# A change to a kernel

A Trainium2 kernel in raw Bass. Each change is traced through the code before it is run; then its result is given, and at the end why.

## The inputs

From the reference program:

~~~python
D_MODEL = 2048
BATCH = 1
SEQ = 256
DEPTH = 1
PLE_DIM = 256
A_HEADS = 16
A_KV_GROUPS = 4
A_REP = A_HEADS // A_KV_GROUPS
HEAD_DIM = 64
A_WIDTH = A_HEADS * HEAD_DIM
A_KV_WIDTH = A_KV_GROUPS * HEAD_DIM
CMP_LEN = 32
CMP_STRIDE = 16
CMP_RATIO = CMP_LEN // CMP_STRIDE
SEL_BLOCK = 64
SEL_TOP_N = 16
WINDOW = 512
Q_BLOCK = 128
FORCE_BONUS = 1000.0
B_WIDTH = D_MODEL // 2
B_GROUPS = 8
B_GROUP_DIM = B_WIDTH // B_GROUPS
B_CHUNK = 128
N_BRANCHES = 2
NEG = -1e30
EPS = 1e-6
IN_SPLITS = [A_WIDTH,
             6 * A_KV_WIDTH,
             3 * A_HEADS,
             A_WIDTH,
             2 * B_WIDTH,
             B_WIDTH,
             N_BRANCHES * D_MODEL]
IN_WIDTH = int(sum(IN_SPLITS))
SPLIT_IDX = [int(c) for c in np.cumsum(IN_SPLITS)[:-1]]
DEPTH_2 = 2
N_META = 16
GRID_W = 64
EPS_2 = 1e-5
N_EVEN = (DEPTH_2 + 1) // 2
N_ODD = DEPTH_2 // 2
SSD_HEAD_DIM = 64
SSD_WIDTH = D_MODEL
SSD_HEADS = SSD_WIDTH // SSD_HEAD_DIM
SSD_GROUPS = 8
SSD_STATE = 128
def setup_inputs(seed=0):
    out = dict(first_inputs(seed))
    for name, value in second_inputs(seed + 1).items():
        if name != "x":
            out[name + "_2"] = value
    return out
def setup_inputs(seed=0):
    import zlib
    import numpy as np
    out = dict(_drawn_inputs(seed))
    spreads = {}
    factors = {'cmp_pe_k': 8.0,
     'cmp_w1_k': 3.673,
     'cmp_w2_k': 3.627,
     'cmp_pe_v': 5.703,
     'ln_v_g': 7.526,
     'ln_v_b': 8.0,
     'sgu_b': 4.974,
     'e_norm_g_2': 3.155,
     'e_conv_b_2': 3.18,
     'e_ssd_norm_g_2': 4.87,
     'e_dw_b_2': 7.323,
     'e_ln_g_2': 8.0,
     'e_ln_b_2': 8.0,
     'o_norm_g_2': 8.0,
     'o_rpb_2': 8.0,
     'final_norm_g_2': 22.166,
     'e_D_2': 37.911}
    for name, (base, spread) in spreads.items():
        noise = np.random.default_rng([zlib.crc32(name.encode()), seed]).standard_normal(out[name].shape)
        drawn = base * np.exp(spread * noise) if base else spread * noise
        out[name] = __import__('jax').numpy.asarray(drawn.astype(out[name].dtype))
    for name, factor in factors.items():
        out[name] = (out[name] * factor).astype(out[name].dtype)
    return out
~~~

## The kernel

This version passes the check below. Parts that the changes do not touch are left out, as marked.

~~~python
from contextlib import ExitStack
import concourse.bass as bass
from concourse import mybir
F = mybir.dt.float32
R = mybir.dt.float32r
ALU = mybir.AluOpType
ACT = mybir.ActivationFunctionType
AX = mybir.AxisListType
ds = bass.ds
P = 128
D = 2048
DT = D // P
S1 = 256
META = 16
T2 = S1 + META
# ... lines 16 to 18 left out
HEADS, GROUPS = 16, 4
# ... lines 20 to 23 left out
BW = 1024
BG = 8
EPS1 = 1e-6
SH, SG, SN = 32, 8, 128
K5, K31 = 5, 31
EPS2 = 1e-5
# ... lines 30 to 40 left out
(R_NORM, R_FINAL, R_ENORM, R_SSD, R_ONORM, R_FNORM, R_LNG, R_LNB, R_DWB, R_LNV) = range(10)
R_DW = 10
R_CW = R_DW + K31
R_CB = R_CW + 2 * K5
R_META = R_CB + 2
NROW = R_META + META
CH = 2048
# ... lines 48 to 57 left out
        self.name, self.its, self.chunks, self.pairs, self.c0, self.p0 = name, its, chunks, pairs, c0, p0
        self.end = c0 + chunks
        self.ppi = pairs // its if its else pairs
ST = {}
_c = _p = 0
for _n, _i, _k, _q in _STREAMS:
    ST[_n] = Stream(_n, _i, _k, _q, _c, _p)
    _c += _k
    _p += _q
CHUNKS = _c
# ... lines 68 to 74 stand in the diff
for _n, _k in _SPLITS:
    SPL[_n] = (_g, _k)
    _g += _k
LO_ENGINE = {"gg": "pool", "xs": "pool", "bc": "pool", "z2": "pool"}
# ... lines 79 to 91 left out
    def do(self, ins):
        ins.then_inc(self.sem, 1)
        self.n += 1
    def sync(self, back=0):
        self.eng.wait_ge(self.sem, self.n - back)
def build(nc, A, out):
    with ExitStack() as ctx:
# ... lines 99 to 101 left out
        def S(name):
            if name not in sems:
                sems[name] = ctx.enter_context(nc.semaphore(name))
            return sems[name]
        raw = [sb(f"raw{i}", [P, CH]) for i in range(RING)]
        whi = [sb(f"whi{i}", [P, CH], R) for i in range(2)]
        wlo = [sb(f"wlo{i}", [P, CH], R) for i in range(2)]
        MH = sb("op_hi", [P, DT, T2], R)
        ML = sb("op_lo", [P, DT, T2], R)
        RES = sb("residual", [P, DT, T2])
        PC = sb("param_cols", [P, DT, NROW])
        ident = sb("ident", [P, P])
        ones = sb("ones", [P, P])
        triF = sb("tri_f", [P, P])
        triB = sb("tri_b", [P, P])
        rstd = sb("rstd", [P, T2])
        ms = sb("ms", [P, T2])
        slopes = sb("slopes", [P, HEADS])
        nslopes = sb("nslopes", [P, HEADS])
# ... lines 121 to 125 left out
        ps = ctx.enter_context(nc.psum_tensor("ps", [P, 8, 512], F))
        def ar(off, *dims):
            n = 1
            for d in dims:
                n *= d
            assert off + n <= AN, (off, dims)
            v = arena[:, off:off + n]
            if len(dims) == 1:
                return v
            names = "abcd"[:len(dims)]
            kw = {names[i]: dims[i] for i in range(len(dims))}
            return v.rearrange(f"p ({' '.join(names)}) -> p {' '.join(names)}", **kw)
        SQX = ar(16724, 2, 4, T2)
# ... lines 139 to 165 left out
        ZA = ar(13440, 8, S1)
        UV = ar(15488, 16, S1)
        Vv = ar(17536, 8, S1)
        ZB = ar(7168, 8, S1)
# ... lines 170 to 175 left out
        GA = ar(2048, 16, S1)
        GB = ar(9216, 16, S1)
        PLEb = ar(15488, 16, S1)
# ... lines 179 to 184 stand in the diff
        XS = ar(4352, DT, T2)
        ZB2 = ar(8704, DT, T2)
# ... lines 187 to 200 left out
        dtN = sb("dt_nat", [P, 3, 2 * SH])
        cN = sb("cum_nat", [P, 3, 2 * SH])
        sp = [ar(15240 + 192 * i, 3, 2 * SH) for i in range(6)]
        aN = ar(15240 + 192 * 6, 3, 2 * SH)
        alog = ar(15240 + 192 * 7, 2 * SH)
        dtb = ar(15240 + 192 * 7 + 64, 2 * SH)
        CF = ar(13056 + 4352, 2, T2)
        TMP = ar(16724, 2, 2, T2)
        CS = ar(20080, T2)
        SQZ = ar(17812, 3, 2, T2)
        YRS = ar(19444, T2)
# ... lines 212 to 249 left out
        hi_ready, half_done = S("hi_ready"), S("half_done")
        lo_sem = {"dve": S("lo_dve"), "pool": S("lo_pool")}
        acc_free = S("acc_free")
        src_ready, mh_ready, ml_ready = S("src_ready"), S("mh_ready"), S("ml_ready")
# ... lines 254 to 261 left out
        def lo_wait(eng, c, n):
            who, count = LO[2 * c + n]
            eng.wait_ge(lo_sem[who], count)
# ... lines 265 to 321 left out
        def multiply(pe, s, i, n, NT, off=0, tile0=0, need=None):
# ... lines 323 to 328 left out
            lo_wait(pe, c, n)
            for k in range(8):
                t = tile0 + 8 * (i % cpp) + k
                if need is not None and n == 0 and j == 0:
                    g0, groups = SPL[need]
                    per = 8 * cpp // groups
                    if (t - tile0) % per == 0:
                        pe.wait_ge(ml_ready, g0 + (t - tile0) // per + 1)
                wh = hi8[c % 2][:, k, n * P:(n + 1) * P]
                wl = lo8[c % 2][:, k, n * P:(n + 1) * P]
                xh, xl = MH[:, t, off:off + NT], ML[:, t, off:off + NT]
                o = ps[:, b + n, 0:NT]
                nc.tensor.matmul(o, wh, xh, start=(i % cpp == 0 and k == 0), stop=False)
                nc.tensor.matmul(o, wh, xl, start=False, stop=False)
                mm = nc.tensor.matmul(o, wl, xh, start=False, stop=(i % cpp == cpp - 1 and k == 7))
            mm.then_inc(half_done, 1)
        def stream_pe(pe, name, NT=S1, off=0, tile0=0, need=None, lo=0, hi=None):
            s = ST[name]
# ... lines 347 to 352 stand in the diff
            pe.wait_ge(acc_free, s.p0 - 1)
            for h in range(2):
                lo_wait(pe, c, h)
            wh = whi[c % 2][:, 0:DT * n].rearrange("p (t n) -> p t n", t=DT)
            wl = wlo[c % 2][:, 0:DT * n].rearrange("p (t n) -> p t n", t=DT)
            for i, (tok, m) in enumerate(toks):
                o = ps[0:m, 2 * (s.p0 % 2), n * i:n * i + n]
                for t in range(DT):
                    xh, xl = MH[:, t, tok:tok + m], ML[:, t, tok:tok + m]
                    nc.tensor.matmul(o, xh, wh[:, t, :], start=(t == 0), stop=False)
                    nc.tensor.matmul(o, xl, wh[:, t, :], start=False, stop=False)
                    mm = nc.tensor.matmul(o, xh, wl[:, t, :], start=False, stop=(t == DT - 1))
            mm.then_inc(half_done, 2)
        def pairof(par):
            return slice(2 * par, 2 * par + 2)
        def split_op_act(act, name, src, hi, per, free_at=0, only=None):
            g0, n = SPL[name]
            if free_at:
                act.wait_ge(half_done, 2 * free_at)
            for g in range(n) if only is None else [only]:
                act.wait_ge(src_ready, g0 + g + 1)
                nc.scalar.activation(hi(g), src(g), ACT.Copy).then_inc(mh_ready, 1)
        def split_op_dve(dve, name, src, hi, lo, g):
            g0, n = SPL[name]
            dve.wait_ge(mh_ready, g0 + g + 1)
            nc.vector.tensor_tensor(lo(g), src(g), hi(g).bitcast(F), ALU.subtract).then_inc(ml_ready, 1)
        def op(t, NT, n=4, tile0=0, off=0):
# ... lines 380 to 386 stand in the diff
                if by_group is not None:
                    act.wait_ge(by_group, g + 1)
                if e or g >= 2:
                    act.wait_ge(norm_sqfree, 4 * e + g - 1)
                nc.scalar.activation(SQX[:, g % 2, :, 0:NT], src(g), ACT.Square).then_inc(norm_sq, 1)
            act.wait_ge(norm_ms, e + 1)
            nc.scalar.activation(rstd[:, 0:NT], ms[:, 0:NT], ACT.Sqrt).then_inc(norm_rt, 1)
        def norm_pe(pe, name, NT, bank=4):
            e = NORM[name]
            for g in range(4):
                pe.wait_ge(norm_half, 4 * e + g + 1)
                for t in range(2):
                    mm = nc.tensor.matmul(ps[:, bank, 0:NT], ones[:, :], SQX[:, g % 2, t, 0:NT],
                                          start=(g == 0 and t == 0), stop=(g == 3 and t == 1))
                mm.then_inc(norm_sqfree, 1)
        def norm_dve(dve, v, name, NT, eps, bank=4, width=D):
            e = NORM[name]
            for g in range(4):
                dve.wait_ge(norm_sq, 4 * e + g + 1)
                nc.vector.tensor_tensor(SQX[:, g % 2, 0:2, 0:NT], SQX[:, g % 2, 0:2, 0:NT], SQX[:, g % 2, 2:4, 0:NT],
                                        ALU.add).then_inc(norm_half, 1)
            dve.wait_ge(norm_sqfree, 4 * e + 4)
            nc.vector.tensor_scalar(ms[:, 0:NT], ps[:, bank, 0:NT], 1.0 / width, eps, ALU.mult,
                                    ALU.add).then_inc(norm_ms, 1)
            dve.wait_ge(norm_rt, e + 1)
            v.do(nc.vector.reciprocal(rstd[:, 0:NT], rstd[:, 0:NT]))
            v.sync()
        def apply_dve(dve, v, name, src, row, NT, off=0, dst=None):
            g0, _ = SPL[name]
            at = (lambda g: SQX[:, g % 2, :, 0:NT]) if dst is None else dst
            for g in range(5):
                if g < 4:
                    if g >= 2 and dst is None:
                        dve.wait_ge(ml_ready, g0 + g - 1)
                    for t in range(4):
                        ins = nc.vector.scalar_tensor_tensor(
                            out=at(g)[:, t, :], in0=src(g)[:, t, :], scalar=PC[:, 4 * g + t, row:row + 1],
                            in1=rstd[:, 0:NT], op0=ALU.mult, op1=ALU.mult)
                    ins.then_inc(src_ready, 1)
                if g >= 1:
                    split_op_dve(dve, name, at, op(MH, NT), op(ML, NT), g - 1)
        sq_done, sq_used, sq_total = S("sq_done"), S("sq_used"), S("sq_total")
        def hi_scaled(act, name, src, row, g, free_at):
            g0, _ = SPL[name]
# ... lines 431 to 436 left out
        def lo_scaled(dve, name, src, row, g):
            g0, _ = SPL[name]
            dve.wait_ge(mh_ready, g0 + g + 1)
            for t in range(4 * g, 4 * g + 4):
                x = src(t)
                NT = x.shape[-1]
# ... lines 443 to 461 left out
        def _(sp_eng):
# ... lines 463 to 535 left out
        def _(pool):
            g = Steps(pool, S("pool_step"))
            def side(name):
                stream_side(pool, "pool", name)
# ... lines 540 to 545 left out
            g.do(nc.gpsimd.memset(ones[:, :], 1.0))
            g.sync()
            diag(ident, ALU.is_equal, 1)
            diag(triF, ALU.is_ge, 1)
            diag(triB, ALU.is_ge, -1)
# ... lines 551 to 558 stand in the diff
                g.sync()
                pool.sem_inc(S("w1_zeroed"), 1)
# ... lines 561 to 567 left out
            pool.wait_ge(ml_ready, sum(SPL["h1"]))
# ... lines 569 to 633 left out
        def _(act):
            a = Steps(act, S("act_step"))
            def side(name, evac=None, **kw):
                stream_side(act, "act", name, evac, **kw)
# ... lines 638 to 642 left out
            def copy_to(dst, fn, NT, scale=1.0):
                def evac(j, par):
                    nc.scalar.activation(tiles(dst, j), ps[:, pairof(par), 0:NT], fn,
                                         scale=scale).then_inc(acc_free, 1)
                return evac
            def via_tmp(fn, name, NT):
                def evac(j, par):
                    if TMPC[name] + j >= 2:
                        act.wait_ge(S("tmp_used"), TMPC[name] + j - 1)
                    nc.scalar.activation(TMP[:, par, :, 0:NT], ps[:, pairof(par), 0:NT], fn).then_inc(acc_free, 1)
                return evac
# ... lines 654 to 704 left out
            def zuz_to(j):
                t = 2 * j
                dst = ZA[:, t:t + 2] if t < 8 else UV[:, t - 8:t - 6] if t < 24 else ZB[:, t - 24:t - 22]
# ... lines 708 to 736 left out
            for m in range(mg.chunks):
# ... lines 738 to 741 left out
                if m % 2 == 1:
                    j = m // 2
                    pair_wait(act, mg, j)
                    dst = GA[:, 2 * j:2 * j + 2] if j < 8 else GB[:, 2 * j - 16:2 * j - 14]
                    nc.scalar.activation(dst, ps[:, pairof((mg.p0 + j) % 2), 0:S1],
                                         ACT.Copy if j < 8 else ACT.Sigmoid).then_inc(acc_free, 1)
# ... lines 748 to 753 left out
                if m == 3:
                    nc.scalar.activation(ZB, ZB, ACT.Silu).then_inc(S("zb_silu"), 1)
# ... lines 756 to 763 stand in the diff
                if m == 9:
                    for i in range(4):
                        act.wait_ge(S("vn_psum"), i + 1)
                        nc.scalar.activation(VN[:, i // 2, 4 * (i % 2):4 * (i % 2) + 4, :],
                                             ps[:, 4 + i, :].rearrange("p (a n) -> p a n", a=4), ACT.Copy).then_inc(S("vn_ready"), 1)
                if m == 17:
                    act.wait_ge(acc_free, mg.p0 + 8)
                    nc.scalar.activation(GA, GA, ACT.Sigmoid).then_inc(S("ga_sig"), 1)
            split_op_act(act, "p", lambda gg: pT, lambda gg: PH, 1, ST["merge"].end)
            s = ST["ple"]
            for i in range(2):
                for j in range(4 * i, 4 * i + 4):
                    act.wait_ge(S("ple_psum"), j + 1)
                    nc.scalar.activation(PLEb[:, 2 * j:2 * j + 2, :], ps[:, pairof((s.p0 + j) % 2), 0:S1], ACT.Copy).then_inc(acc_free, 1)
# ... lines 778 to 790 left out
            def x1_early(i):
                if i == 15:
                    for gq in range(2):
                        split_op_act(act, "x1", op(RES, S1, off=META), op(MH, S1), 4, ST["out1"].end - 1, only=gq)
            side("out1", pre=x1_early)
            for gq in range(2, 4):
# ... lines 797 to 819 stand in the diff
                x = XS[:, 2 * j:2 * j + 2, :]
                nc.scalar.activation(x, x, ACT.Silu).then_inc(S("xbc_ready"), 1)
# ... lines 822 to 828 left out
            def zb2_to(G):
                def evac(par):
                    dst = ZB2.rearrange("p (h i) n -> p i h n", h=2)[:, ds(G + 0, 1)].rearrange("p a h n -> p (a h) n")
                    nc.scalar.activation(dst, ps[:, pairof(par), 0:T2], ACT.Copy).then_inc(acc_free, 1)
                return evac
            for it in range(SG // 2):
                for gg in range(2):
# ... lines 836 to 838 left out
                    nc.scalar.activation(XST, XS[:, ds(G * 2 + 0, 2), :], ACT.Copy).then_inc(S("staged"), 1)
# ... lines 840 to 878 left out
                nc.scalar.dma_start(bias_dram[:, :, row, :], bass.AP(tab_dram.tensor, row * P + GRID - 1,
                                                                     [[7 * P, SH], [-1, GRID], [1, GRID]])).then_inc(S("bias_stored"), 16)
# ... lines 881 to 888 stand in the diff
                        act.wait_ge(norm_sqfree, 4 * cf + g - 1)
                        nc.scalar.activation(SQX[:, g % 2, :, :], op(GU, T2)(g), ACT.Square).then_inc(norm_sq, 1)
                if i == 5:
                    act.wait_ge(norm_ms, cf + 1)
                    nc.scalar.activation(rstd[:, :], ms[:, :], ACT.Sqrt).then_inc(norm_rt, 1)
# ... lines 894 to 921 left out
            def vo_copies(tq):
                for kt in range(3):
                    i = 3 * tq + kt
                    act.wait_ge(S("vo_psum"), i + 1)
                    n = P if kt < 2 else META
                    nc.scalar.activation(VO[0:n, kt, 512 * tq:512 * tq + 512], ps[0:n, 4 + i % 4, :],
# ... lines 928 to 935 stand in the diff
            kq, z3 = ST["kq"], ST["z3"]
            def soft_exp(U):
# ... lines 938 to 943 left out
            def pt_copies(U):
# ... lines 945 to 947 left out
                nc.scalar.activation(PT2[0:META], ps[0:META, 7, 0:S1].rearrange("p (e n) -> p e n", e=2), ACT.Copy).then_inc(S("n_pt"), 1)
# ... lines 949 to 978 left out
        def _(dve):
            v = Steps(dve, S("dve_step"))
            V = nc.vector
            def side(name, evac=None, **kw):
                stream_side(dve, "dve", name, evac, **kw)
# ... lines 984 to 986 left out
            def tl(j, base=0):
                return slice(base + 2 * j, base + 2 * j + 2)
            v.do(V.memset(small[:, :], 0.0))
            v.sync()
            for n in ("n_acc", "rows_used"):
                dve.sem_inc(S(n), SEED)
            halves(dve, "dve", 0)
            halves(dve, "dve", 1)
            for i in range(8):
                dve.wait_ge(S("xT_psum"), i + 1)
                V.tensor_copy(RES[:, 2 * i:2 * i + 2, META:T2],
                              ps[:, 4 + i % 4, :].rearrange("p (a n) -> p a n", a=2)).then_inc(S("xT_copied"), 1)
            for i in range(4):
                dve.wait_ge(S("pc_psum"), i + 1)
# ... lines 1001 to 1007 stand in the diff
                dve.wait_ge(S(f"w1_landed_{'kv'[j]}"), 96)
# ... lines 1009 to 1111 left out
            for m in range(mg.chunks):
                halves(dve, "dve", mg.c0 + m + 2)
                if m == 1:
                    for i in range(2):
                        dve.wait_ge(S("wst_psum"), i + 1)
                        V.tensor_tensor(WST[:, 4 * i:4 * i + 4, :], ps[:, 6 + i, :].rearrange("p (a n) -> p a n", a=4),
                                        triF[:, :].unsqueeze(1).to_broadcast([P, 4, P]), ALU.mult).then_inc(S("wst_ready"), 1)
                if m == 2:
                    dve.wait_ge(S("v_sum"), 1)
                    v.do(V.tensor_scalar(ms[:, 0:S1], ps[:, 4, 0:S1], 1.0 / BW, None, ALU.mult))
                    v.sync()
# ... lines 1123 to 1131 stand in the diff
                    for t in range(8):
                        v.do(V.scalar_tensor_tensor(out=Vv[:, t, :], in0=Vv[:, t, :], scalar=PC[:, t, R_LNV:R_LNV + 1],
                                                    in1=rstd[:, 0:S1], op0=ALU.mult, op1=ALU.mult))
# ... lines 1135 to 1138 left out
                if m == 8:
                    v.sync()
                    for t in range(8):
                        V.tensor_scalar(Vv[:, t, :], Vv[:, t, :], PC[:, 8 + t, R_LNV:R_LNV + 1], None, ALU.add).then_inc(S("v_normed"), 1)
# ... lines 1143 to 1192 left out
            def add_res(NT, off=0, name=None):
                def evac(j, par):
                    r = RES[:, tl(j), off:off + NT]
                    ins = V.tensor_tensor(r, r, ps[:, pairof(par), 0:NT], ALU.add).then_inc(acc_free, 1)
                return evac
            def out1(j, par):
                add_res(S1, META)(j, par)
                if j % 2 == 1:
                    dve.wait_ge(acc_free, ST["out1"].p0 + j + 1)
                    dve.sem_inc(src_ready, 1)
# ... lines 1203 to 1208 left out
            side("out1", out1, pre=x1_early)
            for gq in range(2, 4):
                x1_lo(gq)
            def ple_add(j, par):
                t = tl(j)
# ... lines 1214 to 1233 stand in the diff
                    dve.wait_ge(acc_free, s.p0 + j + 1)
                    d = dst[:, tl(j), 0:NT]
# ... lines 1236 to 1254 stand in the diff
                    if d == 0 and i:
                        V.memset(TRI[:, 0, i, 0:P * i], 0.0)
# ... lines 1257 to 1285 stand in the diff
                mid = K31 // 2
                def w(tap):
                    return PC[:, tile, R_DW + tap:R_DW + tap + 1]
# ... lines 1289 to 1296 left out
                for n in range(cuts[part], cuts[part + 1]):
                    d = taps[n] - mid
                    lo, hi = max(0, -d), T2 - max(0, d)
# ... lines 1300 to 1302 left out
                if part == 3:
                    v.sync()
                    v.do(V.scalar_tensor_tensor(out=x, in0=x, scalar=w(mid), in1=acc[0], op0=ALU.mult, op1=ALU.add))
                    v.sync()
                    v.do(V.scalar_tensor_tensor(out=x, in0=acc[1], scalar=PC[:, tile, R_DWB:R_DWB + 1], in1=x, op0=ALU.add, op1=ALU.add))
                    v.sync()
# ... lines 1309 to 1321 stand in the diff
                V.tensor_copy(CF[0:SH, d, :], ps[0:SH, 4 + d, 0:T2]).then_inc(S("cum_rows_ready"), 1)
            def conv5(name, half):
                def evac(j, par):
                    def col(k, c):
                        return PC[:, 2 * j + k, c:c + 1]
# ... lines 1327 to 1330 left out
                    for tap in (0, 1, 3, 4):
                        d = tap - 2
                        lo, hi = max(0, -d), T2 - max(0, d)
# ... lines 1334 to 1343 left out
            side("xs", conv5("xs", 0), extra=conv_tile(4))
# ... lines 1345 to 1418 left out
            def z2_times(j, par):
                times(XS, "z2", T2)(j, par)
                if j % 2 == 1:
                    dve.wait_ge(S("tmp_used"), TMPC["z2"] + j + 1)
                    dve.sem_inc(src_ready, 1)
# ... lines 1424 to 1433 left out
            ya_lo(3)
            v.sync()
# ... lines 1436 to 1443 stand in the diff
                V.tensor_tensor(YT, ps[:, pairof(par), 0:T2], YRS.unsqueeze(1).to_broadcast([P, 2, T2]), ALU.mult).then_inc(acc_free, 1)
                dve.wait_ge(acc_free, ST["oa"].p0 + j + 1)
                r = RES[:, tl(j), 0:T2]
                v.do(V.tensor_tensor(r, r, YT, ALU.add))
                v.sync()
            cf = NORM["cf"]
            def cf_half(g):
                dve.wait_ge(norm_sq, 4 * cf + g + 1)
                V.tensor_tensor(SQX[:, g % 2, 0:2, :], SQX[:, g % 2, 0:2, :], SQX[:, g % 2, 2:4, :],
                                ALU.add).then_inc(norm_half, 1)
# ... lines 1454 to 1498 left out
            def ob_add(j, par):
                add_res(T2)(j, par)
                if j % 2 == 1:
                    dve.wait_ge(acc_free, ST["ob"].p0 + j + 1)
                    dve.sem_inc(src_ready, 1)
# ... lines 1504 to 1509 left out
            side("ob", ob_add, pre=ob_pre)
# ... lines 1511 to 1513 left out
            h3_lo(3)
# ... lines 1515 to 1522 stand in the diff
                V.scalar_tensor_tensor(out=dst[:, tl(j), 0:NT], in0=ps[:, pairof(p % 2), 0:NT], scalar=by,
                                       in1=rstd[:, off:off + NT].unsqueeze(1).to_broadcast([P, 2, NT]),
                                       op0=ALU.mult, op1=ALU.mult).then_inc(acc_free, 1)
            def v_evac(j, par):
# ... lines 1527 to 1605 left out
        def _(pe):
            T = nc.tensor
# ... lines 1608 to 1769 left out
            for i in range(2):
                c = s.c0 + i
                wh = whi[c % 2][:, :].rearrange("p (t n) -> p t n", t=2)
                wl = wlo[c % 2][:, :].rearrange("p (t n) -> p t n", t=2)
                for j in range(4):
                    pr = 4 * i + j
                    pe.wait_ge(acc_free, s.p0 + pr - 1)
                    if j % 2 == 0:
                        lo_wait(pe, c, j // 2)
                    for n in range(2):
                        o = ps[:, 2 * ((s.p0 + pr) % 2) + n, 0:S1]
                        cc = slice((2 * j + n) * P, (2 * j + n + 1) * P)
                        for k in range(2):
                            T.matmul(o, wh[:, k, cc], PH[:, k, :], start=(k == 0), stop=False)
                            T.matmul(o, wh[:, k, cc], PL[:, k, :], start=False, stop=False)
                            mm = T.matmul(o, wl[:, k, cc], PH[:, k, :], start=False, stop=(k == 1))
                    mm.then_inc(S("ple_psum"), 1)
                    if j % 2 == 1:
                        pe.wait_ge(S("ple_psum"), pr + 1)
                        pe.sem_inc(half_done, 1)
# ... lines 1790 to 1808 stand in the diff
                    n = P if i < 2 else META
                    mm = T.transpose(ps[0:n, 4, 64 * i + SH * d:64 * i + SH * d + SH], CF[0:SH, d, P * i:P * i + n], ident[0:SH, 0:SH])
            mm.then_inc(S("cn_psum"), 1)
            stream_pe(pe, "bc", NT=T2)
# ... lines 1813 to 1845 left out
            cf = NORM["cf"]
# ... lines 1847 to 1952 left out
~~~

## The check

Each version is built for the chip and then run in the instruction-level simulator with its race detector on. The run must end, and the outputs must be finite and agree with the reference within bounds. A version can fail by a data race, a semaphore race, a deadlock, NaN or inf, wrong values, a read of memory that it has not written, or a refusal by the build. The simulator fills memory that was never written with NaN and refuses most reads of bytes that still belong to an earlier tile. The race detector takes semaphore waits and drains, with what follows from them, as order. Queue order serves between TensorE's matmuls and transposes, except in the row-tile case below; on another engine it does not order a compute instruction's write after an earlier compute instruction's read, whatever the distance. It also counts as data races, when nothing orders them, two engines on one PSUM bank and 32-partition quadrant, reads included; two matmuls from different row tiles of one tiling mode into one bank and quadrant; and two Pool instructions in which different Q7 cores both read or both write the same 16 partitions, the cores being counted from each operand's start partition. A wait on an engine's compute instruction covers its earlier compute instructions. Most reads of SBUF or PSUM bytes last written under another tensor's name are refused, padding included.

## Change 1, to the kernel above

~~~diff
--- before.py
+++ after.py
@@ -68,7 +68,7 @@
 STREAM_OF = [n for n, _, k, _ in _STREAMS for _j in range(k)]
 NATURAL = {"gate": 48, "dt": 64}
 KIND = [n if n in NATURAL or n == "ple" else "" for n in STREAM_OF]
-_SPLITS = [("h1", 4), ("p", 1), ("oa1", 4), ("ob1", 4), ("merged", 4), ("x1", 4), ("h2", 4), ("ya", 4),
+_SPLITS = [("h1", 4), ("p", 1), ("oa1", 4), ("ob1", 4), ("merged", 4), ("x1", 4), ("h2", 4), ("h2s", 4), ("ya", 4),
            ("yb", 4), ("h3", 4), ("o3", 4)]
 SPL = {}
 _g = 0
@@ -179,6 +179,12 @@
         G2 = ar(0, 16, S1)
         pnat = ar(0, 2, PLE)
         pT = ar(512, 2, S1)
+        SQP = ar(9216, 3, 2, 2, S1)
+        MEG = ar(14688, DT, META)
+        SQM = ar(14944, DT, META)
+        FEG = ar(20336, DT)
+        H2S = ar(8704, DT, T2)
+        DTF = ar(4352, T2)
         PH, PL = MH[:, 8:10, 0:S1], ML[:, 8:10, 0:S1]
         GU = ar(0, DT, T2)
         XBC = ar(4352, 32, T2)
@@ -347,6 +353,21 @@
             for i in range(lo, s.chunks if hi is None else hi):
                 for n in range(2):
                     multiply(pe, s, i, n, NT, off, tile0, need)
+        def narrow(pe, name, n, NT):
+            s = ST[name]
+            c = s.c0
+            pe.wait_ge(acc_free, s.p0 - 1)
+            for h in range(2):
+                lo_wait(pe, c, h)
+            wh = whi[c % 2][:, 0:DT * n].rearrange("p (t n) -> p t n", t=DT)
+            wl = wlo[c % 2][:, 0:DT * n].rearrange("p (t n) -> p t n", t=DT)
+            o = ps[0:n, 2 * (s.p0 % 2), 0:NT]
+            for t in range(DT):
+                xh, xl = MH[:, t, 0:NT], ML[:, t, 0:NT]
+                nc.tensor.matmul(o, wh[:, t, :], xh, start=(t == 0), stop=False)
+                nc.tensor.matmul(o, wh[:, t, :], xl, start=False, stop=False)
+                mm = nc.tensor.matmul(o, wl[:, t, :], xh, start=False, stop=(t == DT - 1))
+            mm.then_inc(half_done, 2)
         def natural(pe, name, toks, n):
             s = ST[name]
             c = s.c0
@@ -380,7 +401,7 @@
             return lambda g: t[:, tile0 + n * g:tile0 + n * (g + 1), off:off + NT]
         norm_sq, norm_sqfree = S("norm_sq"), S("norm_sqfree")
         norm_half, norm_ms, norm_rt = S("norm_half"), S("norm_ms"), S("norm_rt")
-        NORM = {n: i for i, n in enumerate(["h1", "fin1", "h2", "cf", "fin2"])}
+        NORM = {n: i for i, n in enumerate(["h1", "cf", "fin2"])}
         def norm_act(act, name, src, NT, by_group=None):
             e = NORM[name]
             for g in range(4):
@@ -551,8 +572,7 @@
             for h in range(HEADS):
                 sl = 2.0 ** (-8.0 * (h + 1) / HEADS)
                 nc.gpsimd.memset(slopes[:, h:h + 1], sl)
-                ins = nc.gpsimd.memset(nslopes[:, h:h + 1], -sl)
-            ins.then_inc(S("slopes_ready"), 1)
+                nc.gpsimd.memset(nslopes[:, h:h + 1], -sl)
             def zero_w1(j):
                 g.do(nc.gpsimd.memset(W1[j], 0.0))
                 g.do(nc.gpsimd.memset(W2[j], 0.0))
@@ -756,8 +776,8 @@
                     act.wait_ge(S("v_centred"), 1)
                     nc.scalar.activation(SQv, Vv, ACT.Square).then_inc(S("v_sq"), 1)
                 if m == 5:
-                    act.wait_ge(S("v_ms"), 1)
-                    nc.scalar.activation(rstd[:, 0:S1], ms[:, 0:S1], ACT.Sqrt).then_inc(S("v_rt"), 1)
+                    act.wait_ge(S("factor_ms"), 1)
+                    nc.scalar.activation(rstd[:, 0:S1], ms[:, 0:S1], ACT.Sqrt).then_inc(S("factor_rt"), 1)
                 if m == 6:
                     act.wait_ge(S("wst_psum"), 2)
                     nc.scalar.dma_start(pnat, A["p"][0, 0].rearrange("(t p) n -> p t n", p=P)).then_inc(S("p_landed"), 16)
@@ -797,23 +817,69 @@
                 split_op_act(act, "x1", op(RES, S1, off=META), op(MH, S1), 4, ST["out1"].end, only=gq)
             def pgate(j, par):
                 nc.scalar.activation(tiles(G2, j), ps[:, pairof(par), 0:S1], ACT.Sigmoid).then_inc(acc_free, 1)
-            side("pgate", pgate)
-            act.wait_ge(S("x2_ready"), 1)
-            norm_act(act, "fin1", op(RES, S1, off=META), S1)
-            act.wait_ge(S("block2_in"), 1)
+            def x2_squares(j):
+                act.wait_ge(S("x2_done"), j + 1)
+                if j >= 3:
+                    act.wait_ge(S("x2_summed"), j - 2)
+                slot = 0 if j == 0 else 1 + j % 2
+                nc.scalar.activation(SQP[:, slot, 0], RES[:, 2 * j:2 * j + 2, META:T2], ACT.Square)
+                for k in range(2):
+                    t = 2 * j + k
+                    ins = nc.scalar.activation(SQP[:, slot, 1, k], RES[:, t, META:T2], ACT.Square, scale=PC[:, t, R_FINAL:R_FINAL + 1])
+                ins.then_inc(S("x2_squared"), 1)
+            def h2_hi(gq, free_at):
+                g0, _ = SPL["h2"]
+                act.wait_ge(half_done, 2 * free_at)
+                act.wait_ge(S("gains_ready"), 1)
+                act.wait_ge(src_ready, g0 + gq + 1)
+                nc.scalar.activation(MH[:, 4 * gq:4 * gq + 4, 0:META], MEG[:, 4 * gq:4 * gq + 4], ACT.Copy)
+                for t in range(4 * gq, 4 * gq + 4):
+                    ins = nc.scalar.activation(MH[:, t, META:T2], RES[:, t, META:T2], ACT.Copy, scale=FEG[:, t:t + 1])
+                ins.then_inc(mh_ready, 1)
+            def pgate_pre(i):
+                if i == 1:
+                    nc.scalar.activation(SQM, RES[:, :, 0:META], ACT.Square).then_inc(S("x2_squared"), 1)
+                if i % 2 == 0 and i >= 4:
+                    x2_squares(i // 2 - 2)
+                if i == 15:
+                    h2_hi(0, ST["pgate"].end - 1)
+                    h2_hi(1, ST["pgate"].end - 1)
+            side("pgate", pgate, pre=pgate_pre)
+            x2_squares(6)
+            x2_squares(7)
+            h2_hi(2, ST["pgate"].end)
+            h2_hi(3, ST["pgate"].end)
+            act.wait_ge(S("x2_done"), 8)
             nc.scalar.dma_start(dtb, bass.AP(A["e_dt_bias_2"].tensor, 0, [[0, P], [1, 2 * SH]])).then_inc(S("dt_params"), 16)
             nc.scalar.dma_start(alog, bass.AP(A["e_A_log_2"].tensor, 0, [[0, P], [1, 2 * SH]])).then_inc(S("dt_params"), 16)
-            norm_act(act, "h2", op(RES, T2), T2, S("block2_in"))
-            split_op_act(act, "h2", lambda gg: SQX[:, gg % 2], op(MH, T2), 4, ST["pgate"].end)
-            side("gv", copy_to(GU, ACT.Copy, T2))
+            def r12_roots(i):
+                if i == 0:
+                    act.wait_ge(S("factor_ms"), 2)
+                    nc.scalar.activation(rstd[:, :], rstd[:, :], ACT.Sqrt, scale=1.0 / D)
+                    nc.scalar.activation(ms[:, META:T2], ms[:, META:T2], ACT.Sqrt).then_inc(S("factor_rt"), 1)
+            side("gv", extra=r12_roots)
             one("dt")
-            act.wait_ge(S("dtr_ready"), 1)
-            act.wait_ge(S("dt_params"), 32)
-            nc.scalar.activation(sp[1], sp[0], ACT.Abs).then_inc(S("sp_abs"), 1)
-            act.wait_ge(S("sp_abs"), 1)
-            nc.scalar.activation(sp[1], sp[1], ACT.Exp, scale=-1.0).then_inc(S("sp_exp"), 1)
-            nc.scalar.activation(alog, alog, ACT.Exp).then_inc(S("sp_exp"), 1)
-            side("gg", via_tmp(ACT.Sigmoid, "gg", T2))
+            def gg_sigmoid(i):
+                if i == 1:
+                    softplus_exp()
+                if i % 2 == 1:
+                    act.wait_ge(acc_free, ST["gg"].p0 + i // 2 + 1)
+                    t_ = TMP[:, (ST["gg"].p0 + i // 2) % 2]
+                    nc.scalar.activation(t_, t_, ACT.Sigmoid).then_inc(S("gg_sig"), 1)
+            def softplus_exp():
+                act.wait_ge(S("dtr_ready"), 1)
+                act.wait_ge(S("dt_params"), 32)
+                nc.scalar.activation(sp[1], sp[0], ACT.Abs).then_inc(S("sp_abs"), 1)
+                act.wait_ge(S("sp_abs"), 1)
+                nc.scalar.activation(sp[1], sp[1], ACT.Exp, scale=-1.0).then_inc(S("sp_exp"), 1)
+                nc.scalar.activation(alog, alog, ACT.Exp).then_inc(S("sp_exp"), 1)
+            def h2s_early(i):
+                if i == 15:
+                    for gq in range(2):
+                        split_op_act(act, "h2s", op(H2S, T2), op(MH, T2), 4, ST["gg"].end - 1, only=gq)
+            side("gg", pre=h2s_early, extra=gg_sigmoid)
+            for gq in range(2, 4):
+                split_op_act(act, "h2s", op(H2S, T2), op(MH, T2), 4, ST["gg"].end, only=gq)
             side("xs")
             act.wait_ge(acc_free, ST["bc"].p0)
             def silu_xs(j, par):
@@ -881,8 +947,8 @@
             cf = NORM["cf"]
             def cf_steps(i):
                 if i == 0:
-                    act.wait_ge(S("ya_ms"), 1)
-                    nc.scalar.activation(YRS, YRS, ACT.Sqrt).then_inc(S("ya_rt"), 1)
+                    act.wait_ge(S("factor_ms"), 3)
+                    nc.scalar.activation(YRS, YRS, ACT.Sqrt).then_inc(S("factor_rt"), 1)
                 if i in (1, 3):
                     for g in (i - 1, i):
                         act.wait_ge(S("cf_centred"), g + 1)
@@ -928,8 +994,8 @@
                                          ACT.Copy).then_inc(S("vo_ready"), 1)
             def v_extra(i):
                 if i == 0:
-                    act.wait_ge(S("h3_ms"), 1)
-                    nc.scalar.activation(rstd[:, :], ms[:, :], ACT.Sqrt).then_inc(S("h3_rt"), 1)
+                    act.wait_ge(S("factor_ms"), 4)
+                    nc.scalar.activation(rstd[:, :], ms[:, :], ACT.Sqrt).then_inc(S("factor_rt"), 1)
                 if i in (4, 8, 12):
                     vo_copies(i // 4 - 1)
             side("v", extra=v_extra)
@@ -1001,7 +1067,7 @@
                 V.tensor_copy(PC[:, 4 * i:4 * i + 4, :],
                               ps[:, 4 + i, 0:4 * NROW].rearrange("p (a n) -> p a n", a=4)).then_inc(S("pc_ready"), 1)
             dve.wait_ge(S("pc_ready"), 4)
-            V.tensor_copy(RES[:, :, 0:META], PC[:, :, R_META:NROW]).then_inc(S("meta_ready"), 1)
+            V.tensor_copy(RES[:, :, 0:META], PC[:, :, R_META:NROW])
             norm_dve(dve, v, "h1", S1, EPS1)
             apply_dve(dve, v, "h1", op(RES, S1, off=META), R_NORM, S1)
             def blocks(j):
@@ -1123,9 +1189,9 @@
                     V.tensor_tensor(Vv, Vv, ms[:, 0:S1].unsqueeze(1).to_broadcast([P, 8, S1]), ALU.subtract).then_inc(S("v_centred"), 1)
                 if m == 4:
                     dve.wait_ge(S("v_var"), 1)
-                    V.tensor_scalar(ms[:, 0:S1], ps[:, 5, 0:S1], 1.0 / BW, EPS1, ALU.mult, ALU.add).then_inc(S("v_ms"), 1)
+                    V.tensor_scalar(ms[:, 0:S1], ps[:, 5, 0:S1], 1.0 / BW, EPS1, ALU.mult, ALU.add).then_inc(S("factor_ms"), 1)
                 if m == 5:
-                    dve.wait_ge(S("v_rt"), 1)
+                    dve.wait_ge(S("factor_rt"), 1)
                     v.do(V.reciprocal(rstd[:, 0:S1], rstd[:, 0:S1]))
                 if m == 6:
                     v.sync()
@@ -1214,20 +1280,75 @@
                 dve.wait_ge(acc_free, ST["pgate"].p0 + j + 1)
                 v.do(V.tensor_tensor(PLEb[:, t, :], PLEb[:, t, :], G2[:, t, :], ALU.mult))
                 v.sync()
-                v.do(V.tensor_tensor(RES[:, t, META:T2], RES[:, t, META:T2], PLEb[:, t, :], ALU.add))
-            side("pgate", ple_add)
+                V.tensor_tensor(RES[:, t, META:T2], RES[:, t, META:T2], PLEb[:, t, :], ALU.add).then_inc(S("x2_done"), 1)
+                if j % 2 == 1:
+                    dve.wait_ge(S("x2_done"), j + 1)
+                    dve.sem_inc(src_ready, 1)
+            def x2_sum(j):
+                dve.wait_ge(S("x2_squared"), j + 2)
+                if j >= 2:
+                    dve.wait_ge(S("x2_summed"), j - 1)
+                V.tensor_tensor(SQP[:, 0], SQP[:, 0], SQP[:, 1 + j % 2], ALU.add).then_inc(S("x2_summed"), 1)
+            def h2_lo(gq):
+                g0, _ = SPL["h2"]
+                dve.wait_ge(mh_ready, g0 + gq + 1)
+                V.tensor_tensor(ML[:, 4 * gq:4 * gq + 4, 0:META], MEG[:, 4 * gq:4 * gq + 4], MH[:, 4 * gq:4 * gq + 4, 0:META].bitcast(F), ALU.subtract)
+                for t in range(4 * gq, 4 * gq + 4):
+                    ins = V.scalar_tensor_tensor(out=ML[:, t, META:T2], in0=RES[:, t, META:T2], scalar=FEG[:, t:t + 1],
+                                                 in1=MH[:, t, META:T2].bitcast(F), op0=ALU.mult, op1=ALU.subtract)
+                ins.then_inc(ml_ready, 1)
+            def pgate_pre(i):
+                if i == 1:
+                    V.tensor_tensor(MEG, RES[:, :, 0:META], PC[:, :, R_ENORM:R_ENORM + 1].to_broadcast([P, DT, META]), ALU.mult)
+                    V.tensor_tensor(FEG, PC[:, :, R_FINAL:R_FINAL + 1].rearrange("p t a -> p (t a)"),
+                                    PC[:, :, R_ENORM:R_ENORM + 1].rearrange("p t a -> p (t a)"), ALU.mult).then_inc(S("gains_ready"), 1)
+                    dve.wait_ge(S("gains_ready"), 1)
+                if i == 5:
+                    dve.wait_ge(S("x2_sums"), 1)
+                    v.do(V.tensor_reduce(rstd[:, 0:META], ps[:, 5, 0:DT * META].rearrange("p (t c) -> p c t", t=DT), AX.X, ALU.add))
+                    v.sync()
+                    v.do(V.tensor_scalar(rstd[:, 0:META], rstd[:, 0:META], D * EPS2, None, ALU.add))
+                if i % 2 == 1 and i >= 7:
+                    x2_sum(i // 2 - 2)
+                if i == 15:
+                    h2_lo(0)
+                    h2_lo(1)
+            side("pgate", ple_add, pre=pgate_pre)
+            x2_sum(6)
+            x2_sum(7)
+            h2_lo(2)
+            h2_lo(3)
             v.sync()
-            dve.sem_inc(S("x2_ready"), 1)
-            norm_dve(dve, v, "fin1", S1, EPS1)
-            for t in range(DT):
-                ins = V.scalar_tensor_tensor(out=RES[:, t, META:T2], in0=RES[:, t, META:T2], scalar=PC[:, t, R_FINAL:R_FINAL + 1],
-                                             in1=rstd[:, 0:S1], op0=ALU.mult, op1=ALU.mult)
-                if t % 4 == 3:
-                    ins.then_inc(S("block2_in"), 1)
-            dve.wait_ge(S("block2_in"), 4)
-            norm_dve(dve, v, "h2", T2, EPS2)
-            apply_dve(dve, v, "h2", op(RES, T2), R_ENORM, T2)
-            side("gv")
+            def r12(i):
+                dve.wait_ge(S("x2_sums"), 2)
+                v.do(V.tensor_scalar(ms[:, META:T2], ps[:, 4, 0:S1], 1.0 / D, EPS1, ALU.mult, ALU.add))
+                v.sync()
+                V.scalar_tensor_tensor(out=rstd[:, META:T2], in0=ms[:, META:T2], scalar=D * EPS2, in1=ps[:, 4, S1:2 * S1],
+                                       op0=ALU.mult, op1=ALU.add).then_inc(S("factor_ms"), 1)
+                dve.wait_ge(S("factor_rt"), 2)
+                v.do(V.reciprocal(rstd[:, :], rstd[:, :]))
+                v.do(V.reciprocal(ms[:, META:T2], ms[:, META:T2]))
+                v.sync()
+            def by_r12(dst, j, par):
+                return V.tensor_tensor(dst, ps[:, pairof(par), 0:T2], rstd[:, :].unsqueeze(1).to_broadcast([P, 2, T2]), ALU.mult).then_inc(acc_free, 1)
+            def gv_evac(j, par):
+                by_r12(GU[:, tl(j), :], j, par)
+            def gv_extra(i):
+                if i == 0:
+                    r12(i)
+                if i == 2:
+                    V.tensor_tensor(H2S[:, :, 0:META], MEG, rstd[:, 0:META].unsqueeze(1).to_broadcast([P, DT, META]), ALU.mult)
+                if 3 <= i < 11:
+                    for t in (2 * i - 6, 2 * i - 5):
+                        ins = V.scalar_tensor_tensor(out=H2S[:, t, META:T2], in0=RES[:, t, META:T2], scalar=FEG[:, t:t + 1], in1=rstd[:, META:T2],
+                                                     op0=ALU.mult, op1=ALU.mult)
+                    if i % 2 == 0:
+                        ins.then_inc(src_ready, 1)
+                if 8 <= i < 16:
+                    for t in (2 * i - 16, 2 * i - 15):
+                        v.do(V.scalar_tensor_tensor(out=RES[:, t, META:T2], in0=RES[:, t, META:T2], scalar=PC[:, t, R_FINAL:R_FINAL + 1],
+                                                    in1=ms[:, META:T2], op0=ALU.mult, op1=ALU.mult))
+            side("gv", gv_evac, extra=gv_extra)
             def times(dst, name, NT, per=2, base=0):
                 s = ST[name]
                 def evac(j, par):
@@ -1236,19 +1357,11 @@
                     V.tensor_tensor(d, d, TMP[:, par, :, 0:NT], ALU.mult).then_inc(S("tmp_used"), 1)
                 return evac
             one("dt")
+            dve.wait_ge(half_done, 2 * ST["dt"].end)
+            V.tensor_tensor(DTF[0:2 * SH], ps[0:2 * SH, 2 * (ST["dt"].p0 % 2), 0:T2], rstd[0:2 * SH, :], ALU.mult).then_inc(acc_free, 1)
             v.do(V.memset(sp[0], 0.0))
             v.do(V.memset(TRI, 1.0))
-            dve.wait_ge(S("dt_params"), 32)
-            dve.wait_ge(half_done, 2 * ST["dt"].end)
-            dve.wait_ge(acc_free, ST["dt"].p0)
             v.sync()
-            b = 2 * (ST["dt"].p0 % 2)
-            v.do(V.tensor_tensor(sp[0][:, 0:2, :], ps[:, b, 0:128].rearrange("p (a n) -> p a n", a=2),
-                                 dtb.unsqueeze(1).to_broadcast([P, 2, 2 * SH]), ALU.add))
-            v.do(V.tensor_tensor(sp[0][0:META, 2, :], ps[0:META, b, 128:192], dtb[0:META], ALU.add))
-            v.sync()
-            dve.sem_inc(acc_free, 1)
-            dve.sem_inc(S("dtr_ready"), 1)
             for i in range(3):
                 for d, tri in enumerate((triF, triB)):
                     n = P if i < 2 else META
@@ -1257,29 +1370,38 @@
                     if d == 1 and i < 2:
                         V.memset(TRI[:, 1, i, P * i + P:T2], 0.0)
                     v.do(V.tensor_copy(TRI[:, d, i, P * i:P * i + n], tri[:, 0:n]))
-            dve.wait_ge(S("sp_exp"), 2)
-            v.do(V.tensor_scalar(sp[2], sp[1], 2.0, None, ALU.add))
-            v.sync()
-            v.do(V.reciprocal(sp[2], sp[2]))
-            v.sync()
-            v.do(V.tensor_tensor(sp[2], sp[1], sp[2], ALU.mult))
-            v.sync()
-            v.do(V.tensor_tensor(sp[3], sp[2], sp[2], ALU.mult))
-            v.sync()
-            v.do(V.tensor_scalar(sp[4], sp[3], 1.0 / 19, None, ALU.mult))
-            for k in range(8, 0, -1):
+            def dt_bias():
+                dve.wait_ge(S("dt_params"), 32)
+                dve.wait_ge(S("dt_psum"), 1)
+                v.do(V.tensor_tensor(sp[0][:, 0:2, :], ps[:, 4, 0:128].rearrange("p (a n) -> p a n", a=2),
+                                     dtb.unsqueeze(1).to_broadcast([P, 2, 2 * SH]), ALU.add))
+                v.do(V.tensor_tensor(sp[0][0:META, 2, :], ps[0:META, 4, 128:192], dtb[0:META], ALU.add))
                 v.sync()
-                v.do(V.scalar_tensor_tensor(out=sp[4], in0=sp[4], scalar=1.0 / (2 * k + 1), in1=sp[3], op0=ALU.add, op1=ALU.mult))
-            v.sync()
-            v.do(V.scalar_tensor_tensor(out=sp[4], in0=sp[4], scalar=1.0, in1=sp[2], op0=ALU.add, op1=ALU.mult))
-            v.do(V.tensor_scalar(sp[5], sp[0], 0.0, None, ALU.max))
-            v.sync()
-            v.do(V.scalar_tensor_tensor(out=dtN[:, :, :], in0=sp[4], scalar=2.0, in1=sp[5], op0=ALU.mult, op1=ALU.add))
-            v.sync()
-            v.do(V.scalar_tensor_tensor(out=aN, in0=dtN[:, :, :], scalar=-1.0, in1=alog.unsqueeze(1).to_broadcast([P, 3, 2 * SH]),
-                                        op0=ALU.mult, op1=ALU.mult))
-            v.sync()
-            dve.sem_inc(S("a_nat_ready"), 1)
+                dve.sem_inc(S("dtr_ready"), 1)
+            def softplus():
+                dve.wait_ge(S("sp_exp"), 2)
+                v.do(V.tensor_scalar(sp[2], sp[1], 2.0, None, ALU.add))
+                v.sync()
+                v.do(V.reciprocal(sp[2], sp[2]))
+                v.sync()
+                v.do(V.tensor_tensor(sp[2], sp[1], sp[2], ALU.mult))
+                v.sync()
+                v.do(V.tensor_tensor(sp[3], sp[2], sp[2], ALU.mult))
+                v.sync()
+                v.do(V.tensor_scalar(sp[4], sp[3], 1.0 / 19, None, ALU.mult))
+                for k in range(8, 0, -1):
+                    v.sync()
+                    v.do(V.scalar_tensor_tensor(out=sp[4], in0=sp[4], scalar=1.0 / (2 * k + 1), in1=sp[3], op0=ALU.add, op1=ALU.mult))
+                v.sync()
+                v.do(V.scalar_tensor_tensor(out=sp[4], in0=sp[4], scalar=1.0, in1=sp[2], op0=ALU.add, op1=ALU.mult))
+                v.do(V.tensor_scalar(sp[5], sp[0], 0.0, None, ALU.max))
+                v.sync()
+                v.do(V.scalar_tensor_tensor(out=dtN[:, :, :], in0=sp[4], scalar=2.0, in1=sp[5], op0=ALU.mult, op1=ALU.add))
+                v.sync()
+                v.do(V.scalar_tensor_tensor(out=aN, in0=dtN[:, :, :], scalar=-1.0, in1=alog.unsqueeze(1).to_broadcast([P, 3, 2 * SH]),
+                                            op0=ALU.mult, op1=ALU.mult))
+                v.sync()
+                dve.sem_inc(S("a_nat_ready"), 1)
             def conv31(tile, part):
                 x = GU[:, tile, :]
                 acc = [ps[:, 6, 0:T2], ps[:, 7, 0:T2]]
@@ -1309,13 +1431,34 @@
                     v.do(V.tensor_tensor(CSUM[:, :], CSUM[:, :], x, ALU.add))
             def conv_tile(base):
                 return lambda i: conv31(base + i // 4, i % 4)
+            def gg_scale(j, par):
+                by_r12(TMP[:, par], j, par)
+            def gg_times(j):
+                dve.wait_ge(S("gg_sig"), j + 1)
+                d = GU[:, tl(j), :]
+                V.tensor_tensor(d, d, TMP[:, (ST["gg"].p0 + j) % 2], ALU.mult).then_inc(S("tmp_used"), 1)
             def conv_gg(i):
-                for k in {0: ()}.get(i, (i - 1,)) + ((15,) if i == 15 else ()):
+                if i % 2 == 0 and i >= 2:
+                    gg_times(i // 2 - 1)
+                if i == 0:
+                    dt_bias()
+                if i == 1:
+                    softplus()
+                for k in {0: (), 1: (), 14: (12, 13), 15: (14, 15)}.get(i, (i - 2,)):
                     if k % 4 == 0:
                         dve.wait_ge(S("tmp_used"), TMPC["gg"] + k // 8 + 1)
                     conv31(k // 4, k % 4)
+            def h2s_lo(gq):
+                split_op_dve(dve, "h2s", op(H2S, T2), op(MH, T2), op(ML, T2), gq)
+            def h2s_early(i):
+                if i == 15:
+                    h2s_lo(0)
+                    h2s_lo(1)
             v.do(V.memset(CSUM[:, :], 0.0))
-            side("gg", times(GU, "gg", T2), extra=conv_gg)
+            side("gg", gg_scale, extra=conv_gg, pre=h2s_early)
+            h2s_lo(2)
+            h2s_lo(3)
+            gg_times(7)
             dve.wait_ge(S("tmp_used"), TMPC["gg"] + 8)
             for d in range(2):
                 dve.wait_ge(S("cum_psum"), d + 1)
@@ -1436,8 +1579,8 @@
             dve.sem_inc(S("conv31_done"), 1)
             def ya_scale():
                 dve.wait_ge(sq_total, 1)
-                V.tensor_scalar(YRS, ps[:, 4, 0:T2], 1.0 / D, EPS2, ALU.mult, ALU.add).then_inc(S("ya_ms"), 1)
-                dve.wait_ge(S("ya_rt"), 1)
+                V.tensor_scalar(YRS, ps[:, 4, 0:T2], 1.0 / D, EPS2, ALU.mult, ALU.add).then_inc(S("factor_ms"), 1)
+                dve.wait_ge(S("factor_rt"), 3)
                 v.do(V.reciprocal(YRS, YRS))
                 v.sync()
             def oa_add(j, par):
@@ -1515,8 +1658,8 @@
             def odd_scale(i):
                 if i == 0:
                     dve.wait_ge(sq_total, 2)
-                    V.tensor_scalar(ms[:, :], ps[:, 4, 0:T2], 1.0 / D, EPS2, ALU.mult, ALU.add).then_inc(S("h3_ms"), 1)
-                    dve.wait_ge(S("h3_rt"), 1)
+                    V.tensor_scalar(ms[:, :], ps[:, 4, 0:T2], 1.0 / D, EPS2, ALU.mult, ALU.add).then_inc(S("factor_ms"), 1)
+                    dve.wait_ge(S("factor_rt"), 4)
                     v.do(V.reciprocal(rstd[:, :], rstd[:, :]))
                     v.sync()
             def scaled(dst, j, p, off, NT, by=1.0):
@@ -1790,19 +1933,31 @@
             stream_pe(pe, "upa", need="oa1")
             stream_pe(pe, "upb", tile0=8, need="ob1")
             stream_pe(pe, "out1", need="merged")
-            stream_pe(pe, "pgate", need="x1")
-            norm_pe(pe, "fin1", S1)
-            norm_pe(pe, "h2", T2)
-            stream_pe(pe, "gv", NT=T2, need="h2")
-            natural(pe, "dt", [(0, P), (P, P), (2 * P, META)], 2 * SH)
-            stream_pe(pe, "gg", NT=T2)
+            stream_pe(pe, "pgate", need="x1", hi=3)
+            pe.wait_ge(S("x2_squared"), 1)
+            T.matmul(ps[:, 5, 0:DT * META], ones[:, :], SQM.rearrange("p t c -> p (t c)"), start=True, stop=True).then_inc(S("x2_sums"), 1)
+            stream_pe(pe, "pgate", lo=3)
+            stream_pe(pe, "gv", NT=T2, need="h2", hi=1)
+            pe.wait_ge(S("x2_summed"), 7)
+            for k in range(2):
+                mm = T.matmul(ps[:, 4, :].rearrange("p (a n) -> p a n", a=2), ones[:, :], SQP[:, 0, :, k, :], start=(k == 0), stop=(k == 1))
+            mm.then_inc(S("x2_sums"), 1)
+            stream_pe(pe, "gv", NT=T2, lo=1)
+            narrow(pe, "dt", 2 * SH, T2)
+            stream_pe(pe, "gg", NT=T2, hi=1)
+            pe.wait_ge(acc_free, ST["gg"].p0)
+            for i in range(3):
+                n = P if i < 2 else META
+                mm = T.transpose(ps[0:n, 4, 64 * i:64 * i + 64], DTF[0:2 * SH, P * i:P * i + n], ident[0:2 * SH, 0:2 * SH])
+            mm.then_inc(S("dt_psum"), 1)
+            stream_pe(pe, "gg", NT=T2, lo=1)
             pe.wait_ge(S("a_nat_ready"), 1)
             for d in range(2):
                 for i in range(3):
                     n = P if i < 2 else META
                     mm = T.matmul(ps[0:SH, 4 + d, 0:T2], aN[0:n, i, SH * d:SH * d + SH], TRI[0:n, d, i, :], start=(i == 0), stop=(i == 2))
                 mm.then_inc(S("cum_psum"), 1)
-            stream_pe(pe, "xs", NT=T2)
+            stream_pe(pe, "xs", NT=T2, need="h2s")
             pe.wait_ge(S("cum_rows_ready"), 2)
             for d in range(2):
                 for i in range(3):
~~~

### Trace

1. The diff, in order.
   - `_SPLITS` gains `("h2s", 4)` after `h2`, so later group numbers shift by 4.
   - New arena views are SQP, MEG, SQM, FEG, H2S and DTF.
   - `narrow` is added for `dt`, and `NORM` loses `fin1` and `h2`.
   - Pool drops `slopes_ready`, and DVE drops the `meta_ready` increment.
   - `v_ms`, `ya_ms` and `h3_ms` become `factor_ms`. The matching `_rt` names become `factor_rt`.
   - ACT gains `x2_squares`, `h2_hi`, `pgate_pre`, `r12_roots`, `gg_sigmoid` and `h2s_early`.
   - DVE gains `x2_sum`, `h2_lo`, `r12`, `gv_extra`, `dt_bias`, `softplus`, `gg_scale` and `gg_times`.
   - PE splits `pgate` at chunk 3, and `gv` and `gg` at chunk 1. It puts sums in banks 5 and 4 and dt transposes in bank 4.

2. Arena extents. SQP is 9216 + 3·2·2·256 = 12288. MEG is 14688..14944, SQM 14944..15200, PLEb starts at 15488, and FEG is 20336..20352. CS also ends at 20352, so the end is within existing use. H2S is 8704..13056 and covers SQP. Is SQP still read when H2S is written? H2S is first written at `gv_extra(2)`, after `r12` waited `x2_sums` ≥ 2, which follows PE's read of SQP. That overlap is ordered.

3. Merged semaphores. DVE increments `factor_ms` in the order v (1), r12 (2), ya (3), h3 (4), and between them it waits `factor_rt` at 1, 2, 3, 4. ACT alone increments `factor_rt`, after waiting the same number on `factor_ms`. Each value has one producer, so no wait can be met by a wrong increment.

4. `x2_squared` and `x2_summed`. ACT gives `x2_squared` = 1 for SQM at `i == 1`, then squares j = 0..5 at i = 4, 6, ..., 14, and 6 and 7 after the stream. That makes 9 in all. `x2_sum(j)` waits for j + 2: j=1 needs 3 (SQM, squares 0 and 1), and j=7 needs 9. DVE sums j = 1..5 at i = 7..15, then 6 and 7, giving `x2_summed` = 7, which is the PE wait. Slots: squares(3) rewrites slot 2 after `x2_summed` ≥ 1, and that is sum(1), slot 2's reader. squares(4) on slot 1 waits for 2, which is sum(2). The rotation closes.

5. The arithmetic. With m = mean x2² and S the weighted sum of squares, `rstd` = D·EPS2·(m+EPS1) + S. After Sqrt with `scale=1.0 / D` and a reciprocal it equals the product of the two norm factors. Meta columns get the sum plus D·EPS2 and the same root. Bank 4 takes 2·256 = 512 fp32, exactly one bank; bank 5 takes 256.

6. Does the `x2_sums` wait at DVE `i == 5` hang? PE's SQM matmul needs pgate chunks 0..2 and ACT's `i == 1`. By then DVE has prepared halves two chunks ahead, so nothing circular appears. `dt_bias` waits `dt_psum`. PE reaches it after gg chunk 0 and `acc_free` from DVE's DTF multiply, which comes before `side("gg")`. `softplus_exp` at ACT `i == 1` waits `dtr_ready` from DVE `i == 0`. These chains end.

7. Operand handover into `gv`. The operand is now written by ACT `h2_hi` into MH and by DVE `h2_lo` into ML. Groups 0 and 1 (tiles 0-7) are written in `pre` at i = 15. Groups 2 and 3 (tiles 8-15) come after the stream: ACT does `x2_squares(6)`, `x2_squares(7)`, `h2_hi(2, ...)`, `h2_hi(3, ...)`, and DVE does `x2_sum(6)`, `x2_sum(7)`, `h2_lo(2)`, `h2_lo(3)`.

8. PE reads them by `t = tile0 + 8 * (i % cpp) + k`. A 2048-deep contraction is 16 tiles, so cpp = 2: chunk 0 reads tiles 0-7 and chunk 1 reads tiles 8-15, both for pair 0. The guard is `if need is not None and n == 0 and j == 0`, with per = 16 // 4 = 4. Chunk 0 under `need="h2", hi=1` waits `ml_ready` at g0+1 (t=0) and g0+2 (t=4). The waits g0+3 (t=8) and g0+4 (t=12) belong to chunk 1. That chunk is issued by `stream_pe(pe, "gv", NT=T2, lo=1)`, with `need=None`, so both waits are gone. The pgate split at `hi=3` differs: chunks 0 and 1 stay inside the `need` call.

9. Does another wait cover chunk 1? Between the calls PE waits `x2_summed` ≥ 7. That is `x2_sum(7)`, issued on DVE before `h2_lo(2)`. It depends on ACT's squares(7), issued before `h2_hi(2)`. It therefore covers neither write. The SQP matmuls carry only an increment.

10. The weight waits. `lo_wait(pe, c, n)` for gv chunk 1 is met by halves prepared two chunks ahead, as in `halves(dve, "dve", mg.c0 + m + 2)`. For pgate i = 15 that is gv chunk 1, done inside `side("pgate", ...)`, before `h2_hi(2)` and `h2_lo(2)`. An `acc_free` wait for pair 0 concerns earlier evacuations. The pair is the same as for chunk 0, and the last pgate evacuation also precedes `h2_lo(2)`. Lines 323 to 328 are left out; the printed guard holds the only `ml_ready` wait seen in `multiply`.

11. The timing is close too. After sum(7) DVE must still run `h2_lo(2)` and `h2_lo(3)`, ten instructions, while PE has two matmuls before chunk 1 touches tiles 8, 9 and on. The Trainium skill's overview says engines are independent and that unsynced concurrent access to the same memory is a real hazard. MH and ML tiles 8-15 are written by ACT and DVE and read by PE with no edge.

12. The remaining splits. `gg` at `hi=1` reads the same h2 operand, complete by then. `xs` carries `need="h2s"` whole, and its MH overwrites wait `half_done` at gg's end. TMP slots in gg: `gg_times(j-2)` precedes `gg_scale(j)` on DVE, yet `gg_scale` carries no printed `tmp_used` wait. For par reuse, `conv_gg(i)` runs `gg_times(i // 2 - 1)` at even i. Some `tmp_used` waits sit in the conv steps only at k % 4 == 0, so this is a second, weaker exposure of the same kind.

13. Weighing. The semaphore merges and the new buffers hold. The missing `need` on gv chunk 1 leaves a write and a read of MH/ML tiles 8-15 unordered on every schedule. The race detector should meet this before any comparison of values. The forecast is a data race.

Verdict before the run: it fails with a data race (chance of passing: 7 in 100).

### Result

The version failed with a data race.

~~~text
RaceCondition: Single-core race (core 0)
READ(op_hi) without proper synchronization with prior op WRITE(op_hi) which is Activation instruction #539, but this READ is only synchronized with Activation instructions through #538.
Prior Instruction I-2524 : ACT Activation wait:S[src_ready]>=24 out=[dt.float32r@op_hi_set+2176:[[4352, 128], [272, 4], [1, 16]]] in=[dt.float32@arena_set+14816:[[20352, 128], [1, 64]], 0, 1, 0] func=ActivationFunctionType.Copy 
Current Instruction I-16922 :  PE Matmult wait:S[lo_dve]>=273 out=[dt.float32@ps_set+1024:[[4096, 128], [1, 272]]] in=[dt.float32r@op_hi_set+2176:[[4352, 128], [1, 272]], dt.float32r@whi0_set:[[2048, 128], [1, 128]]] start_tensor_calc=False stop_tensor_calc=False tile_size=(128, 128) tile_position=(0, 0) 
~~~

## Trying a fix

Step 8 found this. In the message, offset 2176 is 8 × 272, so PE reads tile 8 of `op_hi`. ACT's wait `src_ready` ≥ 24 is `h2_hi(2)`, since `h2` starts at 21. The `lo=1` call of `gv` must carry `need="h2"`.

~~~diff
--- before.py
+++ after.py
@@ -1943,5 +1943,5 @@
                 mm = T.matmul(ps[:, 4, :].rearrange("p (a n) -> p a n", a=2), ones[:, :], SQP[:, 0, :, k, :], start=(k == 0), stop=(k == 1))
             mm.then_inc(S("x2_sums"), 1)
-            stream_pe(pe, "gv", NT=T2, lo=1)
+            stream_pe(pe, "gv", NT=T2, need="h2", lo=1)
             narrow(pe, "dt", 2 * SH, T2)
             stream_pe(pe, "gg", NT=T2, hi=1)
~~~

Chunk 1 then waits for `ml_ready` at 24 and 25. Each such increment follows DVE's wait on `mh_ready`, so both halves of tiles 8-15 are ordered. ACT and DVE write them before entering their `gv` streams and need only `pgate` finished, so no circle appears. The other split calls read complete operands. What remains is a fault hidden behind this one, such as TMP reuse in `gg`, whose order rests on left-out convolution lines. Chance of passing: 83 in 100.

The patched version passed the check.

The pass confirms that chunk 1 of `gv` lacked only its operand waits. It settles nothing about a chip, where the patched version was not run. The patch cures the fault and gives up only PE's early start on tiles 8-15. "need only `pgate` finished" is too narrow: the writes also wait for `gains_ready`, `src_ready` and `mh_ready`, none of which needs `gv`. The `TMP` doubt was a guess at left-out lines.

## Why change 1 failed

The deciding rule comes from the race detector's message: a read by one engine must be ordered after another engine's write. Before the change one call, `stream_pe(pe, "gv", NT=T2, need="h2")`, carried all four group waits. The Trainium skill's architecture page calls unsynced concurrent access a real hazard between independent engines, so a chip could read stale operands too (not run).

The trace in hindsight. The forecast was right. Steps 8 and 9 decided it: per = 4 puts the waits g0+3 and g0+4 in chunk 1, and `x2_summed` >= 7 covers ACT only through `x2_squares(7)` and DVE only through `x2_sum(7)`. Neither `h2_hi(2)` nor `h2_lo(2)` is ordered before it.

Step 12 has a false phrase: "its MH overwrites wait `half_done` at gg's end". Groups 0 and 1 wait for `ST["gg"].end - 1`; only groups 2 and 3 wait for `ST["gg"].end`.

Step 12 also names "a second, weaker exposure" on `TMP`. The patched version keeps those lines and passed, so the checker found no race there; what orders them lies partly in left-out lines. Step 10's timing of the weight halves and step 8's j for chunk 1 rest on left-out lines too. The pass also settles the doubts on slots, merged semaphores and hangs for the simulator.

To carry over. When one streamed multiply is split into two calls, check that each call still carries the operand-ready waits for the tiles its own chunks read first, or comes after another wait that covers those writes. Check how far any wait placed between the calls reaches on the producing engine.
